# A change to a kernel

A Trainium2 kernel in Tile. Each change is traced through the code before it is run; then its result is given, and at the end why.

## The inputs

From the reference program:

~~~python
D_MODEL = 1024
BATCH = 1
SEQ = 1024
DEPTH = 1
CTX_LEN = 256
GRID_W = 64
HG_DK = 128
HG_DV = 128
HG_HEADS = (D_MODEL // 2) // HG_DV
ML_DK = 128
ML_DV = 128
ML_HEADS = (D_MODEL // 2) // ML_DV
HG_KW = HG_HEADS * HG_DK
HG_VW = HG_HEADS * HG_DV
ML_KW = ML_HEADS * ML_DK
ML_VW = ML_HEADS * ML_DV
MIX_WIDTH = HG_VW + ML_VW
HG_CHUNK = 32
ML_CHUNK = 64
CONV_K = 3
N_EXPERTS = 16
EC_CAPACITY = 2
EXPERT_FF = 1024
NORM_EPS = 1e-6
HG_Q = 0
HG_I = HG_Q + HG_KW
HG_G = HG_I + HG_VW
HG_FF = HG_G + HG_VW
ML_Q = HG_FF + 2 * HG_KW
ML_V = ML_Q + 2 * ML_KW
ML_O = ML_V + ML_VW
ML_GATES = ML_O + ML_VW
PROJ_OUT = ML_GATES + 4 * ML_HEADS
kernel_name = "hgrn2_mlstm_ec_moe_diffusion_block"
_drawn_inputs = setup_inputs
def setup_inputs(seed: int = 0) -> dict:
    key = jax.random.key(seed)
    ks = jax.random.split(key, 24)
    f32 = jnp.float32
    nrm = lambda k, shape, s: s * jax.random.normal(k, shape, f32)
    D = D_MODEL
    gate_base = jnp.stack([jnp.zeros((ML_HEADS,), f32), jnp.linspace(3.0, 6.0, ML_HEADS, dtype=f32)])
    ml_gate_b = (jnp.broadcast_to(gate_base, (DEPTH, 2, 2, ML_HEADS)) + nrm(ks[10], (DEPTH, 2, 2, ML_HEADS), 0.1)).reshape(DEPTH, 4 * ML_HEADS)
    return {
        "x": nrm(ks[0], (BATCH, SEQ, D), 1.0),
        "c": nrm(ks[1], (BATCH, D), 1.0),
        "ctx": nrm(ks[2], (BATCH, CTX_LEN, D), 1.0),
        "c_ctx": nrm(ks[3], (D,), 1.0),
        "ada_w": nrm(ks[4], (DEPTH, D, 6 * D), 0.5 * D ** -0.5),
        "ada_b": nrm(ks[5], (DEPTH, 6 * D), 0.02),
        "norm1_w": 1.0 + nrm(ks[6], (DEPTH, D), 0.02),
        "w_in": nrm(ks[7], (DEPTH, D, PROJ_OUT), D ** -0.5),
        "conv_w": nrm(ks[8], (DEPTH, CONV_K, CONV_K, 2 * ML_KW), 1.0 / CONV_K),
        "conv_b": nrm(ks[9], (DEPTH, 2 * ML_KW), 0.02),
        "hg_lb_logits": nrm(ks[11], (DEPTH + 1, 2, HG_KW), 0.5),
        "ml_gate_b": ml_gate_b,
        "hg_norm_w": 1.0 + nrm(ks[12], (DEPTH, HG_VW), 0.02),
        "ml_norm_w": 1.0 + nrm(ks[13], (DEPTH, ML_VW), 0.02),
        "w_out": nrm(ks[14], (DEPTH, MIX_WIDTH, D), MIX_WIDTH ** -0.5),
        "norm2_w": 1.0 + nrm(ks[15], (DEPTH, D), 0.02),
        "router_w": nrm(ks[16], (DEPTH, D, N_EXPERTS), D ** -0.5),
        "exp_w_gate": nrm(ks[17], (DEPTH, N_EXPERTS, D, EXPERT_FF), D ** -0.5),
        "exp_w_up": nrm(ks[18], (DEPTH, N_EXPERTS, D, EXPERT_FF), D ** -0.5),
        "exp_w_down": nrm(ks[19], (DEPTH, N_EXPERTS, EXPERT_FF, D), EXPERT_FF ** -0.5),
        "final_norm_w": 1.0 + nrm(ks[20], (D,), 0.02),
    }
def setup_inputs(seed=0):
    import zlib
    import numpy as np
    out = dict(_drawn_inputs(seed))
    spreads = {}
    factors = {'ctx': 4.72,
     'c_ctx': 4.098,
     'ada_b': 3.038,
     'norm1_w': 8.0,
     'conv_b': 64.0,
     'hg_lb_logits': 8.0,
     'hg_norm_w': 8.0,
     'ml_norm_w': 64.0,
     'norm2_w': 8.0,
     'final_norm_w': 8.555,
     'conv_w': 3.255}
    for name, (base, spread) in spreads.items():
        noise = np.random.default_rng([zlib.crc32(name.encode()), seed]).standard_normal(out[name].shape)
        drawn = base * np.exp(spread * noise) if base else spread * noise
        out[name] = __import__('jax').numpy.asarray(drawn.astype(out[name].dtype))
    for name, factor in factors.items():
        out[name] = (out[name] * factor).astype(out[name].dtype)
    return out
~~~

## The kernel

This version passes the check below. Parts that the changes do not touch are left out, as marked.

~~~python
from collections import deque
from contextlib import ExitStack
import concourse.bass as bass
import concourse.tile as tile
from concourse import mybir
from concourse._compat import with_exitstack
from concourse.masks import make_identity
F32 = mybir.dt.float32
F32R = mybir.dt.float32r
BF16 = mybir.dt.bfloat16
I32 = mybir.dt.int32
U32 = mybir.dt.uint32
U8 = mybir.dt.uint8
AF = mybir.ActivationFunctionType
OP = mybir.AluOpType
AX = mybir.AxisListType
P = 128
EPS = 1e-6
# ... lines 19 to 24 left out
def tile_hybrid_block(ctx, tc, x, c, cx, c_ctx, ada_w, ada_b, norm1_w, w_in, conv_w, conv_b,
# ... lines 26 to 31 left out
    V, S, G, T = nc.vector, nc.scalar, nc.gpsimd, nc.tensor
# ... lines 33 to 37 left out
    dram = ctx.enter_context(tc.tile_pool(name="dram", bufs=1, space=bass.MemoryType.DRAM))
# ... lines 39 to 45 left out
    d_g = dram.tile([4, 1024], F32, name="d_g")
# ... lines 47 to 49 left out
    def bank(tag, shape=(P, 512)):
        return psum.tile(list(shape), F32, name=tag, tag=tag, bufs={"mm": 4, "hg": 2, "ms": 2}[tag])
    const = ctx.enter_context(tc.tile_pool(name="const", bufs=1))
    upool = ctx.enter_context(ExitStack())
    up = upool.enter_context(tc.tile_pool(name="up", bufs=1, side="right"))
    wring = upool.enter_context(tc.tile_pool(name="wring", bufs=1, side="right"))
# ... lines 56 to 98 left out
    ident = const.tile([P, P], F32, name="ident")
    make_identity(nc, ident)
    ones = const.tile([P, P], F32, name="ones")
    V.memset(ones, 1.0)
    mhalf = const.tile([P, 16], F32, name="mhalf")
    V.memset(mhalf, -0.5)
    jj = pp.tile([P, P], I32, name="jj")
    G.iota(jj, pattern=[[0, P]], base=0, channel_multiplier=1)
    ii = pp.tile([P, P], I32, name="ii")
    G.iota(ii, pattern=[[1, P]], base=0, channel_multiplier=0)
    xx = pp.tile([P, P], I32, name="xx")
    V.tensor_tensor(xx, ii, jj, op=OP.bitwise_xor)
# ... lines 111 to 113 left out
        V.tensor_scalar(lmask[h], xx, float(h), None, op0=OP.is_ge)
    si = pp.tile([P, 80], I32, name="si")
    for d in range(2):
        sv = si[:, 40 * d:40 * d + 40].rearrange("p (h s) -> p h s", s=10)
        G.iota(sv[:, :, 0:2], pattern=[[2, 4], [1 - 2 * d, 2]], base=64 * d + 32 + d, channel_multiplier=0)
        G.iota(sv[:, :, 2:10], pattern=[[8, 4], [1 - 2 * d, 8]], base=64 * d + 7 * d, channel_multiplier=0)
# ... lines 120 to 124 left out
    V.tensor_scalar(cmask[:, 0, :], dd, 0.5, 1e30, op0=OP.add, op1=OP.mult)
    V.tensor_scalar(cmask[:, 1, :], dd, -1.0, 0.5, op0=OP.mult, op1=OP.add)
    V.tensor_scalar(cmask[:, 1, :], cmask[:, 1, :], 1e30, None, op0=OP.mult)
    def rsqrt(dst, src, n, by=1.0):
        V.tensor_scalar(dst, src, EPS, by, op0=OP.add, op1=OP.mult)
        G.tensor_tensor(dst, dst, mhalf[:, :n], op=OP.pow)
    pc_ = bank("ms")
    T.transpose(pc_[:, 0:16], crow, ident[:16, :16])
    csil = const.tile([P, 8, 2], F32, name="csil")
    sig = S.activation(csil, view(pc_, 0, [[1, 8], [8, 2]]), AF.Sigmoid)
    V.tensor_mul(csil, csil, view(pc_, 0, [[1, 8], [8, 2]]))
    pt = bank("ms")
    T.transpose(pt[:, 0:88], rows, ident[:88, :88])
    T.transpose(pt[:, 88:160], crows, ident[:72, :72])
    cols = const.tile([P, 160], F32, name="cols")
    S.copy(cols, pt[:, :160])
# ... lines 141 to 155 left out
    def make_u(k, which, ts, hi, lo):
        n = len(ts) * P
        pb = bank("mm")
        for q, t in enumerate(ts):
            T.transpose(pb[:, q * P:(q + 1) * P], xs[t][:, k * P:(k + 1) * P], ident)
# ... lines 161 to 165 left out
        else:
            V.tensor_scalar(u[:, :n], pb[:, :n], a, b, op0=OP.mult, op1=OP.add)
# ... lines 168 to 170 left out
    bb = lambda a: a.unsqueeze(2).to_broadcast([P, 2])
    halves = {}
    pending = {}
    def modulate(i):
# ... lines 175 to 178 left out
        pm = bank("hg")
        for k in range(8):
            T.matmul(pm[0:2, :256], csil[:, k, :], adas[i, k // 4][:, k % 4, :, :], start=(k == 0), stop=(k == 7))
        mr = pp.tile([2, 256], F32, name="mr", tag="mr", bufs=2)
        S.copy(mr, pm[0:2, :256])
        pt = bank("ms")
        for b in range(2):
            T.transpose(pt[:, 2 * b:2 * b + 2], mr[:, b * P:(b + 1) * P], ident[:2, :2])
        V.tensor_scalar(modB[:, i, :], pt[:, 0:2], adab[:, i:i + 1], None, op0=OP.add)
        V.tensor_scalar(modA[:, i, :], pt[:, 2:4], adab[:, 8 + i:9 + i], 1.0, op0=OP.add, op1=OP.add)
# ... lines 189 to 200 left out
    V.tensor_scalar(oml, lbt, -1.0, 1.0, op0=OP.mult, op1=OP.add)
    def wload(pieces, more=None):
        his, los = [], []
        for q in range(2):
# ... lines 205 to 209 left out
            for i in range(2):
                hi = wring.tile([P, 2, 272], F32R, name="whi", tag="whi", bufs=6)
                lo = wring.tile([P, 2, 272], F32R, name="wlo", tag="wlo", bufs=6)
                for src, cs in [(raw[:, 2 * i:2 * i + 2, :], slice(0, 256))] + ([(more[:, 4 * q + 2 * i:4 * q + 2 * i + 2, :], slice(256, 272))] if more is not None else []):
                    S.copy(hi[:, :, cs], src)
                    V.tensor_sub(lo[:, :, cs], src, hi[:, :, cs])
                his.append(hi), los.append(lo)
        return lambda k, a, b: (his[k // 2][:, k % 2, a:b], los[k // 2][:, k % 2, a:b])
    def wload1(pool, c0):
# ... lines 219 to 222 left out
        for i in range(2):
            hi = pool.tile([P, 4, P], F32R, name="vhi", tag="vhi", bufs=4)
            lo = pool.tile([P, 4, P], F32R, name="vlo", tag="vlo", bufs=4)
            S.copy(hi, raw[:, 4 * i:4 * i + 4, :])
            V.tensor_sub(lo, raw[:, 4 * i:4 * i + 4, :], hi)
            his.append(hi), los.append(lo)
# ... lines 229 to 235 left out
                    T.matmul(o, l, r[:, k, i * n:(i + 1) * n], start=(k == 0 and q == 0), stop=(k == 7 and q == 2))
    def tok(w, a, b, o, t, hi, lo):
        for k in range(8):
            wh, wl = w(k, a, b)
            ts = slice(t * P, (t + 1) * P)
            for q, (l, r) in enumerate(((hi, wh), (hi, wl), (lo, wh))):
                T.matmul(o, l[:, k, ts], r, start=(k == 0 and q == 0), stop=(k == 7 and q == 2))
    def ada_part(ac, i):
        for k in range(8):
            if k % 4 == 0:
# ... lines 246 to 254 stand in the diff
        T.matmul(pb[0:1, :256], ones[:, 0:1], ac, start=True, stop=True)
        br = wring.tile([P, 256], F32, name="gsg", tag="gsg", bufs=3)[0:1, :]
        load(br, ada_b[2048 + 256 * i:2304 + 256 * i].rearrange("(o n) -> o n", o=1))
        V.tensor_add(br, br, pb[0:1, :256])
        if g == 2:
            nr = wring.tile([P, 256], F32, name="gsg", tag="gsg", bufs=3)[0:1, :]
            load(nr, norm2_w[:, o:o + 256])
            V.scalar_tensor_tensor(br, br, 1.0, nr, op0=OP.add, op1=OP.mult)
        nc.scalar.dma_start(d_g[g:g + 1, o:o + 256], br)
    acs = []
    def ada_next(n=1):
        for _ in range(n):
            if acs and len(acs) < 17:
                ada_row(acs[-1], len(acs) - 1)
            acs.append(wring.tile([P, 256], F32, name="ac", tag="ac", bufs=2) if len(acs) < 16 else None)
            if acs[-1] is not None:
                ada_part(acs[-1], len(acs) - 1)
    def hg_f(pool, f, ps, d, h, sl):
        S.activation(f[:, d, sl], ps, AF.Sigmoid)
        V.tensor_scalar(f[:, d, sl], f[:, d, sl], oml[:, 4 * d + h:4 * d + h + 1], lbt[:, 4 * d + h:4 * d + h + 1],
                        op0=OP.mult, op1=OP.add)
    TOFF = {2: 0, 4: 512, 8: 768, 16: 896, 32: 960, 64: 992, 128: 1008}
    def hg_tree(pool, f, K, Q, qk, A, bufs=2):
# ... lines 278 to 281 left out
        def scores(h):
            pb = bank("hg", [P, 4, P])
            if h:
                kc = pool.tile([P, 512], F32, name="hgc", tag="hgc", bufs=2)
                S.copy(view(kc, 0, [[h, 2], [2 * h, 256 // h], [1, h]]), view(K, 0, [[512 + h, 2], [2 * h, 256 // h], [1, h]]))
            for cc in range(4):
                if h == 0:
                    T.matmul(pb[:, cc, :], qk[:, 1, cc * P:(cc + 1) * P], qk[:, 0, cc * P:(cc + 1) * P], start=True, stop=True)
                else:
                    pat = [[2 * h, P // (2 * h)], [512 + h, 2], [1, h]]
                    T.matmul(pb[:, cc, :], kc[:, cc * P:(cc + 1) * P], view(Q, cc * P, pat), start=True, stop=True)
            return pb
        if A is not None:
            S.copy(A, scores(0))
        h = 1
        while h < P:
            t, o, n = level(h)
            if A is not None:
                V.copy_predicated(A, lmask[h].unsqueeze(1).to_broadcast([P, 4, P]), scores(h))
# ... lines 301 to 311 left out
    def hg_u(pool, K, vslice, U, blocks=((0, 4), (0, 4))):
        for d, (c0, c1) in enumerate(blocks):
            pk = bank("ms", [P, 4, P])
            for cc in range(c0, c1):
                T.transpose(pk[:, cc, :], K[:, d, cc * P:(cc + 1) * P], ident)
            kt = pool.tile([P, 4, P], F32, name="hgk", tag="hgk", bufs=1)
            S.copy(kt[:, c0:c1, :], pk[:, c0:c1, :])
# ... lines 319 to 321 left out
            S.copy(U[:, c0:c1, d, :], pu[:, c0:c1, :])
    def step(out_, prev, decay, u):
        V.scalar_tensor_tensor(out_, prev, decay, u, op0=OP.mult, op1=OP.add)
    def ml_gates(pool):
        mk = lambda name: pool.tile([P, P], F32, name=name)
        gi, gf = mk("gi"), mk("gf")
        for t, dst in enumerate((gi, gf)):
            G.memset(dst, 0.0)
# ... lines 330 to 340 left out
        S.activation(fc, fc, AF.Exp, scale=-1.0)
        S.activation(fc, fc, AF.Ln, bias=ones[:, 0:1])
        V.scalar_tensor_tensor(fc, gf, 0.0, fc, op0=OP.min, op1=OP.subtract)
        V.tensor_tensor_scan(pc, rst, fc, 0.0, op0=OP.mult, op1=OP.add)
        V.tensor_tensor_scan(rev(rc), rev(rs2), rev(fc), 0.0, op0=OP.mult, op1=OP.add)
# ... lines 346 to 354 left out
        V.tensor_tensor_scan(cm[d0], zero[d0], g[d0], -1e30, op0=OP.add, op1=OP.max)
        V.tensor_tensor_scan(rev(cm[d1]), rev(zero[d1]), rev(g[d1]), -1e30, op0=OP.add, op1=OP.max)
# ... lines 357 to 368 left out
        hs = lambda t: t.rearrange("p (h s) -> p h s", s=10)
        V.tensor_add(s0, F_, L_)
        V.tensor_add(s1, C_, L_)
        V.tensor_tensor(hs(s1)[:, :, 0:1], hs(s0)[:, :, 0:1], hs(s1)[:, :, 0:1], op=OP.max)
        V.memset(hs(s0)[:, :, 0:1], -1e30)
        V.tensor_tensor_scan(ma, s0, s1, 0.0, op0=OP.add, op1=OP.max)
        mu, mL = out_[:, 0:80], out_[:, 80:160]
        V.tensor_copy(mu, F_)
        V.tensor_add(hs(mu)[:, :, 1:10], hs(F_)[:, :, 1:10], hs(ma)[:, :, 0:9])
# ... lines 378 to 382 left out
        mcol, mtmp, M = pool.tile([P, 1], F32, name="gmcol"), pool.tile([P, 80], F32, name="gmtmp"), mk("gM")
        V.tensor_mul(mtmp, mm[:, 0:80], perm)
        V.tensor_reduce(mcol, mtmp, axis=AX.X, op=OP.add)
        V.tensor_scalar(M, cm, mcol, None, op0=OP.max)
        V.tensor_add(b, b, M)
        V.tensor_scalar(M, M, -1.0, None, op0=OP.mult)
        for d in range(2):
            load(d_nm[4 * d:4 * d + 4].rearrange("h (c i) -> (h c) i", i=P), M[64 * d:64 * d + 32])
        pt = bank("ms")
        T.transpose(pt[:, 0:128], g, ident)
        T.transpose(pt[:, 128:256], b, ident)
# ... lines 394 to 408 left out
    def ml_k_tok(pool, ksrc, wk_c, shared=True):
        pk = bank("ms", [P, 4, P])
        for h in range(4):
            T.transpose(pk[:, h, :], ksrc(h), ident)
# ... lines 413 to 419 left out
    def ml_u(kt, v1c):
        us = []
        for hp in range(2):
# ... lines 423 to 426 left out
            us.append(pu)
        return us
    def silu2(dst, acc):
        S.activation(dst, acc, AF.Tanh)
        V.scalar_tensor_tensor(dst, dst, 1.0, acc, op0=OP.add, op1=OP.mult)
    kcp = cA.tile([P, 4, 258], F32, name="kcp")
    G.memset(kcp, 0.0)
    v1c = cA.tile([P, 2, 4, 129], F32, name="v1c")
    G.memset(v1c[:, :, :, 128:129], 1.0)
# ... lines 436 to 439 left out
    def gate_rows(pb, n, t, dst):
        if t % 4 == 0:
            gts[n] = cA.tile([P, 4, 16], F32, name="gtok", tag="gtok", bufs=2)
        S.copy(gts[n][:, t % 4, :], pb[:, 256:272])
        if t % 4 == min(n, 4) - 1:
            pt = bank("ms")
            m = (t % 4 + 1) * P
            for q in range(t % 4 + 1):
                T.transpose(pt[0:16, q * P:(q + 1) * P], gts[n][:, q, :], ident)
# ... lines 449 to 451 left out
    def x_steps():
        for hf in range(2):
            ts = range(4 * hf, 4 * hf + 4)
            norm_rows(list(ts))
            yield
            for k in range(8):
                make_u(k, 0, ts, uh[:, k, 512 * hf:512 * hf + 512], ul[:, k, 512 * hf:512 * hf + 512])
# ... lines 459 to 466 left out
    for j, c0 in enumerate(jobs):
# ... lines 468 to 471 left out
        for q in range(2):
# ... lines 473 to 480 left out
            elif j < 6:
                S.copy(kcp[:, 2 * (j - 4) + q, 1:257], pb[:, :256])
            else:
                if j == 6:
                    gate_rows(pb, 2, q, d_gxc)
                S.copy(cv[:, q, 256 * (j - 6):256 * (j - 6) + 256], pb[:, :256])
# ... lines 487 to 491 left out
    for _ in xst:
        pass
    prep.close()
    S0 = const.tile([P, 2, 4, P], F32, name="S0", tag="S0", bufs=1)
# ... lines 496 to 505 left out
    def hg_vx(w, hf):
        for t in range(8):
            pb = bank("mm")
            tok(w, 0, 256 if hf else 272, pb[:, :256 if hf else 272], t, uh, ul)
            if hf == 0:
                gate_rows(pb, 8, t, d_gx)
            S.copy(hv[:, t, 256 * hf:256 * hf + 256], pb[:, :256])
    with tc.tile_pool(name="cml", bufs=1) as ap_:
        with tc.tile_pool(name="chg", bufs=1) as cg:
            def c_tree(hp):
                K = cg.tile([P, 2, 512], F32, name="cK", tag="cK", bufs=1)
                V.tensor_scalar(K, fs[hp], -1.0, 1.0, op0=OP.mult, op1=OP.add)
# ... lines 518 to 520 left out
                for q in range(2):
                    h = 2 * hp + q
                    step(S0[:, 0, h, :], U[:, 2 * q, 0, :], dec(0, 2 * q + 1), U[:, 2 * q + 1, 0, :])
                    step(S0[:, 1, h, :], U[:, 2 * q + 1, 1, :], dec(1, 2 * q), U[:, 2 * q, 1, :])
# ... lines 525 to 528 left out
            for h in range(4):
                pad = kcp[:, h, :]
                acc = ap_.tile([P, 256], F32, name="cacc", tag="cacc", bufs=2)
                V.tensor_scalar(acc, pad[:, 0:256], tapw(3, 4 + h), convb[:, 4 + h:5 + h], op0=OP.mult, op1=OP.add)
                for t in (4, 5):
                    V.scalar_tensor_tensor(acc, pad[:, t - 3:t + 253], tapw(t, 4 + h), acc, op0=OP.mult, op1=OP.add)
# ... lines 535 to 539 left out
            for hf in range(2):
                for t in range(2):
                    pb = bank("mm")
                    tok(ahead, 0, 256, pb[:, :256], t, ch, cl)
                    S.copy(v1c[:, t, 2 * hf:2 * hf + 2, 0:128], pb[:, :256].rearrange("p (h v) -> p h v", h=2))
                if hf == 0:
                    ahead = wload([(ML_V + 256, 256)])
        with tc.tile_pool(name="cst", bufs=1) as cs_:
            for d in (1, 0):
                a, z = (0, 1) if d == 0 else (1, 0)
                kts = [ml_k_tok(cs_, lambda h: kc_[:, h, cc * P:(cc + 1) * P], wkc[:, cc, d], False) for cc in range(2)]
                for hp, u in enumerate(ml_u(kts[a], v1c[:, a])):
                    S.copy(mlc[:, d, 2 * hp:2 * hp + 2, :], u)
# ... lines 553 to 558 left out
    dump("S0", lambda o: o.rearrange("d h k v -> k d h v"), S0)
    cpool.close()
    hgr = const.tile([P, 8, 4], F32, name="hgr")
    with tc.tile_pool(name="hgp", bufs=1) as hp_:
        tl = lambda name, shape, bufs: hp_.tile([P] + shape, F32, name=name, tag=name, bufs=bufs)
        fw = {}
        for h in range(4):
# ... lines 566 to 569 left out
            F = [tl("hgf", [2, 512], 2) for _ in range(2)]
            QK = [tl("hgqk", [2, 512], 2) for _ in range(2)]
            for d in range(2):
                pf = [bank("mm"), bank("mm")]
                feat(w, d * P, (d + 1) * P, pf, uh, ul)
                for hf in range(2):
                    hg_f(hp_, F[hf], pf[hf], d, h, slice(0, 512))
            pq = [bank("mm"), bank("mm")]
            feat(wq, (h % 2) * P, (h % 2 + 1) * P, pq, uh, ul)
            for hf in range(2):
                S.activation(QK[hf][:, 1, :], pq[hf], AF.Sigmoid)
                V.tensor_mul(QK[hf][:, 0, :], QK[hf][:, 1, :], pq[hf])
            Qs, As, Us, decs = [], [], [], []
            for hf in range(2):
                f, qk = F[hf], QK[hf]
                K, Q = tl("hgK", [2, 512], 2), tl("hgQ", [2, 512], 3)
                A, U = tl("hgA", [4, P], 3), tl("hgU", [4, 2, P], 3)
                V.tensor_scalar(K, f, -1.0, 1.0, op0=OP.mult, op1=OP.add)
                G.tensor_add(qk[:, 1, :], K[:, 0, :], K[:, 1, :])
                V.tensor_mul(Q, qk[:, 0, :].unsqueeze(1).to_broadcast([P, 2, 512]), view(f, 512, [[-512, 2], [1, 512]]))
                dec = hg_tree(hp_, f, K, Q, qk, A)
                hg_u(hp_, K, lambda cc: hv[:, 4 * hf + cc, h * P:(h + 1) * P], U, ((0, 4 - hf), (1 - hf, 4)))
                Qs.append(Q), As.append(A), Us.append(U), decs.append(dec)
            def st(d, cc):
                return S0[:, d, h, :] if cc < 0 or cc > 7 else Us[cc // 4][:, cc % 4, d, :]
# ... lines 595 to 598 left out
            for hf in range(2):
                po = bank("ms", [P, 4, P])
                for c4 in range(4):
                    cc = 4 * hf + c4
                    ts = slice(c4 * P, (c4 + 1) * P)
                    T.matmul(po[:, c4, :], As[hf][:, c4, :], hv[:, cc, h * P:(h + 1) * P], start=True, stop=False)
                    T.matmul(po[:, c4, :], Qs[hf][:, 1, ts], st(0, cc - 1), start=False, stop=False)
                    T.matmul(po[:, c4, :], Qs[hf][:, 0, ts], st(1, cc + 1), start=False, stop=True)
                ob = tl("hgo", [4, P], 1)
                for c4 in range(4):
                    S.activation(ob[:, c4, :], po[:, c4, :], AF.Square, scale=KSCALE,
                                 accum_out=hgr[:, 4 * hf + c4, h:h + 1])
                S.copy(ob, po)
                load(d_hg[4 * hf:4 * hf + 4, :, h * P:(h + 1) * P].rearrange("c p v -> p c v"), ob)
        def out_gate(gi, hf, w, ts):
            for t in ts:
                if gi == 0 and t % 4 == 3:
                    ada_next()
                pb = bank("mm")
                tok(w, 0, 256, pb[:, :256], t, uh, ul)
                sg = wring.tile([P, 256], F32, name="gsg", tag="gsg", bufs=3)
                if gi:
                    S.activation(sg, pb[:, :256], AF.Tanh, scale=0.5)
                else:
                    S.activation(sg, pb[:, :256], AF.Sigmoid)
                    V.tensor_mul(sg, sg, pb[:, :256])
                load(d_go[t][:, 512 * gi + 256 * hf:512 * gi + 256 * hf + 256], sg)
        for hf in range(2):
            out_gate(0, hf, wload([(HG_G + 256 * hf, 256)]), range(8))
    V.tensor_scalar(hgr, hgr, EPS, None, op0=OP.add)
    G.tensor_tensor(hgr, hgr, mhalf[:, 0:1].unsqueeze(2).to_broadcast([P, 8, 4]), op=OP.pow)
    hvpool.close()
    if dbg and "hg" in dbg:
        nc.sync.dma_start(dbg["hg"], d_hg.rearrange("c p v -> (c p) v"))
    if stop == "hg":
        return
    tk = ctx.enter_context(tc.tile_pool(name="tk", bufs=1))
    tkr = tk.tile([P, 1024], F32, name="tkr", tag="tkr", bufs=1)
    aff = tkr[:, 0:256].rearrange("p (a b c) -> p a b c", a=2, b=4)
    V.memset(aff, 0.0)
    affS, srt = (tkr[:, 256 * i:256 * i + 256].rearrange("p (a b) -> p a b", a=2) for i in (1, 2))
    srw, sorts = [tkr[:, 768:896], tkr[:, 896:1024], tk.tile([P, P], F32, name="srw")], []
    pos = const.tile([P, 8, 32], F32, name="lm", tag="lm", bufs=1)
    pay = tk.tile([P, 8, 16, 5], BF16, name="pay")
    last = tk.tile([P, 2], F32, name="last")
    slot = tk.tile([P, P], F32, name="slot")
    G.iota(slot, pattern=[[1, P]], base=-999, channel_multiplier=0, allow_small_or_imprecise_dtypes=True)
# ... lines 646 to 648 left out
    with tc.tile_pool(name="tki", bufs=1) as ti:
        pi, fi, m31 = (ti.tile([P, P], I32, name=n) for n in ("pi", "fi", "m31"))
        G.iota(pi, pattern=[[0, P]], base=0, channel_multiplier=1)
        G.iota(fi, pattern=[[1, P]], base=0, channel_multiplier=0)
        G.iota(m31, pattern=[[0, P]], base=31, channel_multiplier=0)
        before = ti.tile([P, P], BF16, name="before")
        V.tensor_tensor(before, fi, pi, op=OP.is_gt)
        V.tensor_tensor(pi, pi, fi, op=OP.bitwise_xor)
        V.tensor_tensor(pi, pi, m31, op=OP.bitwise_and)
        V.tensor_scalar(same, pi, 0.0, None, op0=OP.is_equal)
        V.tensor_mul(low, same, before)
        V.tensor_sub(other, same, ident)
    def sort(dst, src, n, w=P):
# ... lines 662 to 667 left out
        sorts.append(dst)
# ... lines 669 to 687 left out
    def affinities(a, b):
        pt = bank("ms")
        T.transpose(pt[:32 * (b - a), :P], aff[:, 1, a:b].rearrange("p s e -> p (s e)"), ident)
        S.copy(affS[32 * a:32 * b, 1, :], pt[:32 * (b - a), :P])
# ... lines 692 to 694 left out
    for i in range(4):
        vp = mlp.tile([P, 2, 4, 129], F32, name=f"v{i}", tag=f"v{i}", bufs=1)
        G.memset(vp[:, :, :, 128:129], 1.0)
# ... lines 698 to 704 left out
    for p_ in pads:
        G.memset(p_, 0.0)
    def conv(r):
        w = wload1(cvp, ML_Q + P * r)
        pb = [bank("mm"), bank("mm")]
        feat(w, 0, P, pb, uh, ul)
        pad = pads[r % 2]
        for hf in range(2):
            S.copy(view(pad, 66 + 520 * hf, [[65, 8], [1, 64]]), pb[hf].rearrange("p (r c) -> p r c", c=64))
        acc = cvp.tile([P, 16, 64], F32, name="cacc", tag="cacc", bufs=2)
        tap = lambda t: view(pad, 65 * (t // 3) + t % 3, [[65, 16], [1, 64]])
        S.activation(acc, tap(4), AF.Identity, bias=convb[:, r:r + 1], scale=tapw(4, r))
        for t in (3, 5):
            one = cvp.tile([P, 16, 64], F32, name="cone", tag="cone", bufs=2)
            S.mul(one, tap(t), tapw(t, r))
            G.tensor_add(acc, acc, one)
        for t in (0, 1, 2, 6, 7, 8):
            V.scalar_tensor_tensor(acc, tap(t), tapw(t, r), acc, op0=OP.mult, op1=OP.add)
# ... lines 723 to 725 left out
    def ml_v(w, hf, ts):
        for t in ts:
            pb = bank("mm")
            tok(w, 0, 256, pb[:, :256], t, uh, ul)
            S.copy(v1[t][:, 2 * hf:2 * hf + 2, 0:128], pb[:, :256].rearrange("p (h v) -> p h v", h=2))
# ... lines 731 to 735 left out
    def back_u(cc):
        prev = Sbs[-1]
        Sb = tp("Sb", [4, 129], 2)
        for hp, u in enumerate(ml_u(kts.pop(cc), v1[cc])):
# ... lines 740 to 743 left out
        Sbs.append(Sb)
# ... lines 745 to 757 left out
    def bcast(t, src):
        load(t, bass.AP(tensor=src.tensor, offset=src.offset, ap=[[0, P], [1, 1024]]))
        return t
    raws, free, tags = [], deque(), {}
    ew = [w for e in range(17) for w in (((e_gate[e], e_up[e]) if e < 16 else ()) + ((e_down[e - 1],) if e else ()))]
    nraw = iter((i, w.rearrange("(p k) f -> p k f", k=8), k) for i, w in enumerate(ew) for k in range(8))
    def raw_load(n=1):
        for _ in range(n):
            nx = next(nraw, None)
            if nx:
                raw = free.popleft()
                i, w, k = nx
                if i < 47:
                    for q, r in enumerate(raw):
                        load(r, w[:, k, 1024 // len(raw) * q:1024 // len(raw) * (q + 1)])
                elif len(raw) > 1:
                    for q, r in enumerate(raw):
                        load(r, w[:, 2 * (k % 4) + q, 512 * (k // 4):512 * (k // 4) + 512])
                else:
                    load(raw[0].rearrange("p (b f) -> p b f", b=2), w[:, 2 * (k % 4):2 * (k % 4) + 2, 512 * (k // 4):512 * (k // 4) + 512])
                raws.append(raw)
    def take(n):
        raw = next((r for r in free if len(r) == n), free[0])
        free.remove(raw)
# ... lines 782 to 784 left out
    def take_r():
        raw = next(r for r in free if id(r) in tags)
        free.remove(raw)
        return tb(tags[id(raw)], [1024], 1, F32R)
    pairs = []
    def split_w():
        raw, (wh, wl) = raws.pop(0), pairs[0]
        pairs.append(pairs.pop(0))
        for i, r in enumerate(raw):
            cs = slice(1024 // len(raw) * i, 1024 // len(raw) * (i + 1))
            S.copy(wh[:, cs], r)
            V.tensor_sub(wl[:, cs], r, wh[:, cs])
        free.append(raw)
        raw_load()
# ... lines 799 to 802 left out
    def scores(cc):
        qk, MB = tl("qkx", [8, P], 2), tl("MB", [8, P], 2)
        load(qk, d_qk[cc])
        load(MB, bass.AP(tensor=d_nm.tensor, offset=d_nm.offset + cc * P, ap=[[0, P], [1024, 8], [1, P]]))
        pq = bank("hg", [P, 4, P])
        for h in range(4):
            T.matmul(pq[:, h, :], qk[:, 4 + h, :], qk[:, h, :], start=True, stop=True)
        E = tl("E", [2, 4, P], 2)
        for d in range(2):
            for h in range(4):
                S.activation(E[:, d, h, :], MB[:, 4 * d + h, :], AF.Identity, bias=gT[:, cc, d, h:h + 1])
            V.tensor_tensor(E[:, d], E[:, d], cmask[:, d, :].unsqueeze(1).to_broadcast([P, 4, P]), op=OP.min)
        S.activation(E, E, AF.Exp)
        G.tensor_add(MB, MB, mu_b[:, cc].rearrange("p d h -> p (d h)").unsqueeze(2).to_broadcast([P, 8, P]))
        S.activation(MB, MB, AF.Exp)
        for d in range(2):
            V.scalar_tensor_tensor(E[:, d], pq, KSCALE, E[:, d], op0=OP.mult, op1=OP.mult)
            V.tensor_mul(MB[:, 4 * d:4 * d + 4, :], qk[:, 0:4, :], MB[:, 4 * d:4 * d + 4, :])
        kt = ml_k_tok(blk, lambda h: qk[:, 4 + h, :], wkx[:, cc, 0], False) if cc < 7 else None
        return E, MB, kt
    def outputs(cc, E, MB, kt):
        prev = sf[-1]
        if cc < 7:
            sb = tl("sb", [4, 129], 2)
            load(sb.rearrange("p h v -> p (h v)"), d_sb[cc + 1])
        else:
            sb = mlc[:, 1]
        if cc < 7:
            nxt = tp("Sb", [4, 129], 2)
            for hp, u in enumerate(ml_u(kt, v1[cc])):
                for q in range(2):
                    h = 2 * hp + q
                    step(nxt[:, h, :], prev[:, h, :], wsx[:, cc, 0, h:h + 1], u[:, q, :])
            sf.append(nxt)
        den = tp("den", [4, 2], 2)
        hsum = tl("hsum", [4, P], 2)
        for h in range(4):
            pn = bank("mm")[:, :258].rearrange("p (d v) -> p d v", d=2)
            for d in range(2):
                s_ = (prev, sb)[d][:, h, :]
                T.matmul(pn[:, d, :], E[:, d, h, :], v1[cc][:, h, :], start=True, stop=False)
                T.matmul(pn[:, d, :], MB[:, 4 * d + h, :], s_, start=False, stop=True)
            S.activation(den[:, h, :], pn[:, :, 128], AF.Abs)
            V.tensor_max(den[:, h, :], den[:, h, :], emn[:, cc, :, h])
            V.reciprocal(den[:, h, :], den[:, h, :])
            S.mul(hsum[:, h, :], pn[:, 0, :128], den[:, h, 0:1])
            V.scalar_tensor_tensor(hsum[:, h, :], pn[:, 1, :128], den[:, h, 1:2], hsum[:, h, :], op0=OP.mult, op1=OP.add)
        if dbg and "ml" in dbg:
            nc.sync.dma_start(dbg["ml"][cc * P:(cc + 1) * P].rearrange("p (h v) -> p h v", h=4), hsum)
        return hsum
    def normed(hsum):
        r4, bst, mv, nb = tl("r4", [4], 2), tl("bst", [4, 6], 2), tl("mv", [4, 2], 2), tl("nb", [4], 2)
        for h in range(4):
            V.bn_stats(bst[:, h, :], hsum[:, h, :])
            V.bn_aggr(mv[:, h, :], bst[:, h, :])
        rsqrt(r4, mv[:, :, 1], 4, 4.0)
        V.scalar_tensor_tensor(nb, mv[:, :, 0], -1.0, r4, op0=OP.mult, op1=OP.mult)
        for h in range(4):
            S.activation(hsum[:, h, :], hsum[:, h, :], AF.Identity, bias=nb[:, h:h + 1], scale=r4[:, h:h + 1])
        return hsum
    def mixed(cc, hsum):
        hg, go = tp("kin", [4, P], 2), tb("go", [8, P], 2)
        load(hg, d_hg[cc].rearrange("p (h v) -> p h v", h=4))
# ... lines 866 to 874 stand in the diff
                T.transpose(pt[:, k, :], mix[:, 4 * q + k, :], ident)
            S.copy(mh[:, 4 * q:4 * q + 4, :], pt)
            V.tensor_sub(ml_[:, 4 * q:4 * q + 4, :], pt, mh[:, 4 * q:4 * q + 4, :])
        return mh, ml_
    def mixer(cc, mh, ml_):
        row = slice(cc * P, (cc + 1) * P)
        xm = tb("xm", [1024], 2)
        load(xm, x[row])
        for hf in range(2):
            cs = slice(512 * hf, 512 * hf + 512)
            pb = bank("mm")
# ... lines 886 to 892 stand in the diff
    def logits(xm):
        xT = tb("xT", [8, P])
        for q in range(2):
            pt = bank("ms", [P, 4, P])
            for k in range(4):
                T.transpose(pt[:, k, :], view(xm, 4 * q + k, [[8, P]]), ident)
# ... lines 899 to 908 stand in the diff
        vt = tb("vt", [1024])
        S.activation(vt, xm, AF.Square, scale=1.0 / 32, accum_out=r2)
        rsqrt(r2, r2, 1)
        V.scalar_tensor_tensor(vt, xm, r2, A2b, op0=OP.mult, op1=OP.mult)
        G.tensor_add(vt, vt, B2b)
        kept["v"] = load(d_v[row], vt)
        if dbg and "xm" in dbg:
# ... lines 916 to 925 stand in the diff
        V.tensor_scalar(lg, lg, sm_, None, op0=OP.mult)
    wors, sc = {}, {}
# ... lines 928 to 933 stand in the diff
        if isinstance(what, int):
            conv(what)
        elif what == "M":
# ... lines 937 to 942 stand in the diff
            sc[int(what[1])] = scores(int(what[1]))
        elif what == "O0":
            sc[0] = outputs(0, *sc[0])
        elif what == "L0":
            sc[0] = normed(sc[0])
        elif what[0] == "k":
            back_k(int(what[1]))
        elif what[0] == "u":
            back_u(int(what[1]))
        else:
            piece("vo".index(what[0]) * 2 + int(what[1]), int(what[2]), int(what[3]))
    upool.close()
    mpb = ctx.enter_context(tc.tile_pool(name="mpb", bufs=1, side="right"))
    woh, wol = [], []
    for k in range(8):
# ... lines 958 to 970 stand in the diff
        V.scalar_tensor_tensor(wol[k], wor, onw[:, k:k + 1], woh[k], op0=OP.mult, op1=OP.subtract)
        if k + 3 < 8:
            load_wo(k + 3)
    rw = part(tb("xT", [8, P])).rearrange("p (a e) -> p a e", e=16)[:, 0:8]
# ... lines 975 to 1001 stand in the diff
            V.tensor_scalar(mods, mods, -1.0, None, op0=OP.mult)
            V.tensor_tensor(rwb, rw, mods[:, 0, :].unsqueeze(2).to_broadcast([P, 8, 16]), op=OP.mult)
            V.tensor_tensor(rwa, rw, mods[:, 1, :].unsqueeze(2).to_broadcast([P, 8, 16]), op=OP.mult)
# ... lines 1005 to 1011 stand in the diff
        if cc == 5:
            pt = bank("ms")
            T.transpose(pt[:, :P], aff[:, 0].rearrange("p s e -> p (s e)"), ident)
            S.copy(affS[:, 0, :], pt[:, :P])
            sort(srt[:, 0, :], affS[:, 0, :], P)
            best = merge(srt[:, 0, :], (64, 32), tmp)
        if cc == 6:
            r_ = lambda n, sh: tl(n, sh, 2, F32R)
            sl = [part(r_("qkx", [8, P])) if i % 3 == 0 else part(r_("MB", [8, P])) if i % 3 == 1 else
                  r_("E", [2, 4, P]).rearrange("p a b c -> p (a b c)") for i in range(6)]
            sl += [flat3(mlp.tile([P, 2, 4, 129], F32R, name="v3", tag="v3", bufs=1)),
                   flat3(const.tile([P, 2, 4, 129], F32R, name="mlc", tag="mlc", bufs=1))]
            pairs.extend((sl[2 * i], sl[2 * i + 1]) for i in range(4))
            early = [split_w() for _ in range(4)]
            affinities(0, 2)
            sort(srt[:, 1, :], affS[:, 1, :], 64)
            b2 = merge(srt[:, 1, :], (32,), tmp)
            best = top(32, best[:32], b2[:32], tmp[2])
    for k in range(8):
        for n in ("wh", "wl"):
            free.append([tb(f"{n}{k}", [1024])])
            tags[id(free[-1])] = f"{n}{k}"
# ... lines 1034 to 1045 stand in the diff
    s7, t7 = srt[:, 0, :], srt[:, 1, :]
    for h in range(2):
        first = (S.copy if h else V.tensor_copy)(s7[64 * h:64 * h + 64, 0:64], pt[0:64, 64 * h:64 * h + 64])
    if dbg and "aff" in dbg:
        for t in range(8):
            nc.sync.dma_start(dbg["aff"][:, t * P:(t + 1) * P], affS[32 * (t % 4):32 * (t % 4) + 16, t // 4, :])
    sort(t7, s7[:, 0:64], P, 64)
    V.tensor_copy(tmp[0][2][0:64, 0:64], t7[64:P, 0:64])
    m = tmp[0][:2]
    a, b = t7[0:64, 0:64], view(tmp[0][2][0:64], 63, [[-1, 64]])
# ... lines 1056 to 1060 left out
    tau = tb("tau", [1])
# ... lines 1062 to 1064 left out
    (gt, eq), (sg_, se) = ((t[:, 0:2], t[:, 2:4]) for t in (tp("kin", [4, P], 2) for _ in range(2)))
    one2 = ones[:, 0:1].to_broadcast([P, 256])
    V.tensor_scalar(gt, affS, tau, None, op0=OP.is_gt)
    V.tensor_scalar(eq, affS, tau, None, op0=OP.is_equal)
    V.tensor_tensor_scan(flat(sg_), one2, flat(gt), 0.0, op0=OP.mult, op1=OP.add)
    V.tensor_tensor_scan(flat(se), one2, flat(eq), 0.0, op0=OP.mult, op1=OP.add)
    cnt = tb("cnt", [3], 1, BF16)
# ... lines 1072 to 1076 left out
    T.matmul(pt[:, 1:3], same, cnt[:, 0:1].to_broadcast([P, 2]), start=False, stop=False)
    T.matmul(pt[:, 2:3], other, cnt[:, 1:2], start=False, stop=True)
    off = tb("off", [3])
    V.tensor_scalar(off, pt[:, 0:3], -1000.0, None, op0=OP.add)
    V.scalar_tensor_tensor(gt, sg_, off[:, 0:1], gt, op0=OP.add, op1=OP.mult)
    for q in range(2):
        V.scalar_tensor_tensor(eq[:, q, :], se[:, q, :], off[:, 1 + q:2 + q], eq[:, q, :], op0=OP.add, op1=OP.mult)
    found = [V.tensor_add(gt, gt, eq)]
    pt = bank("ms")
    for q in range(2):
        T.transpose(pt[:, q * P:(q + 1) * P], gt[:, q, :], ident)
    placed = S.copy(pos, pt[:, 0:256].rearrange("p (a b) -> p a b", b=32))
    av = aff.rearrange("p q s e -> p (q s) e")[:, :, 0:16]
    rest = tb("lt", [P], 2).rearrange("p (a e) -> p a e", e=16)
    with tc.issue_after(first.ins):
        S.copy(pay[:, :, :, 0], av)
        V.tensor_sub(rest, av, pay[:, :, :, 0])
        S.copy(pay[:, :, :, 1], rest)
        V.tensor_sub(pay[:, :, :, 2], rest, pay[:, :, :, 1])
    G.iota(pay[:, :, :, 3], pattern=[[0, 8], [0, 16]], base=0, channel_multiplier=1, allow_small_or_imprecise_dtypes=True)
    G.iota(pay[:, :, :, 4], pattern=[[P, 8], [0, 16]], base=0, channel_multiplier=0, allow_small_or_imprecise_dtypes=True)
    def pick(e):
        oh = blk.tile([P, 8, P], BF16, name="mkt", tag="mkt", bufs=2)
        with tc.issue_after(found[-1].ins):
            V.tensor_tensor(oh, slot.unsqueeze(1).to_broadcast([P, 8, P]), pos[:, :, e:e + 1].to_broadcast([P, 8, P]), op=OP.is_equal)
# ... lines 1102 to 1104 left out
        got = tb("got", [5], 2)
        S.copy(got, ps[:, 0:5])
        found.append(V.tensor_add(idx[:, e:e + 1], got[:, 3:4], got[:, 4:5]))
        if e > 13:
            V.tensor_add(last[:, e - 14:e - 13], got[:, 3:4], got[:, 4:5])
        V.tensor_reduce(gate[:, e:e + 1], got[:, 0:3], axis=AX.X, op=OP.add)
    if stop == "top":
# ... lines 1112 to 1114 left out
        idg = tb("idg", [16])
# ... lines 1116 to 1119 left out
    xg = tb("vt", [1024])
    xh, xl = (tb(n, [8, P], 1, F32R) for n in ("xT", "mix"))
    def split_t(src, hi, lo):
        for q in range(2):
            pt = bank("ms", [P, 4, P])
            for k in range(4):
                T.transpose(pt[:, k, :], view(src, 4 * q + k, [[8, P]]), ident)
            S.copy(hi[:, 4 * q:4 * q + 4, :], pt)
            V.tensor_sub(lo[:, 4 * q:4 * q + 4, :], pt, hi[:, 4 * q:4 * q + 4, :])
    def weight():
        if early:
            return early.pop(0)
# ... lines 1132 to 1140 left out
    def down(e):
        po = [bank("hg"), bank("hg")]
        prod(hh, hl, po)
        for j in range(2):
            cs = slice(512 * j, 512 * j + 512)
            V.scalar_tensor_tensor(y[:, cs], po[j], gate[:, e:e + 1], g2b[j], op0=OP.mult, op1=OP.mult)
    def scatter(e):
        G.indirect_dma_start(out=d_acc, out_offset=bass.IndirectOffsetOnAxis(ap=idx[:, e:e + 1], axis=0),
                             in_=y, in_offset=None, compute_op=OP.add)
    def gather(e):
        G.indirect_dma_start(out=xg, out_offset=None, in_=d_v,
# ... lines 1152 to 1154 left out
    free.append([const.tile([P, 2, 4, P], F32, name="S0", tag="S0", bufs=1).rearrange("p a b c -> p (a b c)")])
    free.append([flat(tp("kin", [4, P], 2)) for _ in range(2)])
    free.append([tk.tile([P, 1024], F32, name="tkr", tag="tkr", bufs=1)])
    raw_load(3)
# ... lines 1159 to 1161 left out
    for e in range(16):
# ... lines 1163 to 1167 left out
        if e == 0:
            hh, hl = (tb(n, [8, P], 1, F32R) for n in ("mh", "ml"))
            hb, y = (part(tb("go", [8, P], 2)) for _ in range(2))
            for j in range(2):
                g2b.append(part(tl("hsum", [4, P], 2)))
                load(g2b[j], bass.AP(tensor=d_g.tensor, offset=d_g[3].offset + 512 * j, ap=[[0, P], [1, 512]]))
# ... lines 1174 to 1177 left out
        if e == 15:
# ... lines 1179 to 1182 left out
            G.iota(toks, pattern=[[1, 512]], base=0, channel_multiplier=0, allow_small_or_imprecise_dtypes=True)
            ohs = [take_r() for _ in range(2)]
# ... lines 1185 to 1187 left out
        for j in range(2):
            cs = slice(512 * j, 512 * j + 512)
            S.activation(hb[:, cs], pg[j], AF.Silu)
            V.tensor_mul(hb[:, cs], hb[:, cs], pu[j])
# ... lines 1192 to 1197 left out
    for i in range(8):
        accs.append(take(1))
        load(accs[i], d_acc[P * i:P * i + P])
    ys = [[part(tb(n, [8, P], 1, F32R)) for n in ("xT", "mix")]]
    ys += [[[r[:, 512 * j:512 * j + 512] for j in range(2)] for r in (take_r(), take_r())]]
    S.copy(ys[0][0], y)
    G.tensor_sub(ys[0][1], y, ys[0][0])
    sq = tb("sq", [2, 8])
# ... lines 1206 to 1211 left out
    for j in range(2):
        cs = slice(512 * j, 512 * j + 512)
        po = bank("hg")
# ... lines 1215 to 1220 left out
        V.scalar_tensor_tensor(y[:, cs], po, gate[:, 15:16], g2b[j], op0=OP.mult, op1=OP.mult)
        S.copy(ys[1][0][j], y[:, cs])
        V.tensor_sub(ys[1][1][j], y[:, cs], ys[1][0][j])
# ... lines 1224 to 1234 left out
    for t in range(9):
        if t < 8:
            added(t)
        if t:
            a, r = accs[t - 1], tb("fr", [1], 4)
            V.tensor_scalar(r, sq[:, 0, t - 1:t], sq[:, 1, t - 1:t], EPS, op0=OP.add, op1=OP.add)
            pw = G.tensor_tensor(r, r, mhalf[:, :1], op=OP.pow)
        if t < 8:
            with tc.issue_after(pw.ins) if t > 5 else ExitStack():
                G.tensor_mul(accs[t][:, 0:512], accs[t][:, 0:512], fwb[0])
# ... lines 1245 to 1251 left out
def kernel(**inputs):
# ... lines 1253 to 1259 left out
    for name in _INS:
        a = _np.ascontiguousarray(inputs[name])
        arrays[f"in_{name}_dram"] = a
        args.append(nc.dram_tensor(f"in_{name}_dram", a.shape, _mybir.dt.from_np(a.dtype), kind="ExternalInput").ap())
    for i, (shape, dtype) in enumerate(_OUTS):
        dt = _mybir.dt.from_np(_np.dtype(dtype))
        args.append(nc.dram_tensor(f"out_{i}_dram", shape, dt, kind="ExternalOutput").ap())
# ... lines 1267 to 1270 left out
~~~

## The check

Each version is built for the chip and then run in the instruction-level simulator with its race detector on. The run must end, and the outputs must be finite and agree with the reference within bounds. A version can fail by a data race, a semaphore race, a deadlock, NaN or inf, wrong values, a read of memory that it has not written, or a refusal by the build. The simulator fills memory that was never written with NaN and refuses most reads of bytes that still belong to an earlier tile. Tile gives a tile its slot at its first write; tiles of one tag take their slots in the order in which the code first writes them, while other ready work may be reordered; a deadlock over slots is found when the kernel is built.

## Change 1, to the kernel above

~~~diff
--- before.py
+++ after.py
@@ -246,9 +246,9 @@
                 a2 = wring.tile([P, 4, 256], F32, name="wraw", tag="wraw", bufs=3)
                 load(a2, aw[:, k:k + 4, 2048 + 256 * i:2304 + 256 * i])
             if k == 0:
-                V.tensor_scalar(ac, a2[:, 0, :], csil[:, 0, 0:1], None, op0=OP.mult)
+                G.tensor_scalar(ac, a2[:, 0, :], csil[:, 0, 0:1], None, op0=OP.mult)
             else:
-                V.scalar_tensor_tensor(ac, a2[:, k % 4, :], csil[:, k, 0:1], ac, op0=OP.mult, op1=OP.add)
+                G.scalar_tensor_tensor(ac, a2[:, k % 4, :], csil[:, k, 0:1], ac, op0=OP.mult, op1=OP.add)
     def ada_row(ac, i):
         g, o = divmod(i * 256, 1024)
         pb = bank("hg")
@@ -866,9 +866,9 @@
         load(go, d_go[cc].rearrange("p (h v) -> p h v", h=8))
         mix = tb("mix", [8, P], 1)
         for h in range(4):
-            V.scalar_tensor_tensor(mix[:, h, :], hg[:, h, :], hgr[:, cc, h:h + 1], go[:, h, :], op0=OP.mult, op1=OP.mult)
+            G.scalar_tensor_tensor(mix[:, h, :], hg[:, h, :], hgr[:, cc, h:h + 1], go[:, h, :], op0=OP.mult, op1=OP.mult)
         V.scalar_tensor_tensor(mix[:, 4:8, :], go[:, 4:8, :], 1.0, hsum, op0=OP.add, op1=OP.mult)
-        mh, ml_ = tb("mh", [8, P], 1, F32R), tb("ml", [8, P], 1, F32R)
+        mh, ml_ = mixT[cc % 2]
         for q in range(2):
             pt = bank("ms", [P, 4, P])
             for k in range(4):
@@ -886,7 +886,6 @@
             for k in range(8):
                 for q, (l, r) in enumerate(((mh, woh), (mh, wol), (ml_, woh))):
                     T.matmul(pb, l[:, k, :], r[k][:, cs], start=(k == 0 and q == 0), stop=(k == 7 and q == 2))
-            V.tensor_mul(pb, pb, g1b[:, cs])
             V.tensor_add(xm[:, cs], xm[:, cs], pb)
         load(d_acc[row], xm)
         return xm
@@ -899,10 +898,8 @@
             S.copy(xT[:, 4 * q:4 * q + 4, :], pt)
         pl = bank("hg")
         for k in range(8):
-            T.matmul(pl[0:16, 0:P], rwa[:, k, :], xT[:, k, :], start=(k == 0), stop=(k == 7))
-        lt = tb("lt", [P], 2)
-        S.copy(lt[0:16, :], pl[0:16, 0:P])
-        return pl, lt
+            T.matmul(pl[:, 0:16], xT[:, k, :], rwa[:, k, :], start=(k == 0), stop=(k == 7))
+        return pl
     def router(cc, xm):
         row = slice(cc * P, (cc + 1) * P)
         r2 = tb("r2", [1], 2)
@@ -916,10 +913,9 @@
             nc.sync.dma_start(dbg["xm"][row], xm)
             nc.sync.dma_start(dbg["v"][row], vt)
         return r2
-    def affinity(cc, r2, pl, lt):
-        T.transpose(pl[:, P:P + 16], lt[0:16, :], ident[:16, :16])
+    def affinity(cc, r2, pl):
         lg, mx, sm_ = aff[:, cc // 4, cc % 4, 0:16], tb("mx", [1]), tb("sm", [1])
-        V.scalar_tensor_tensor(lg, pl[:, P:P + 16], r2, cb, op0=OP.mult, op1=OP.add)
+        V.scalar_tensor_tensor(lg, pl[:, 0:16], r2, cb, op0=OP.mult, op1=OP.add)
         V.tensor_reduce(mx, lg, axis=AX.X, op=OP.min)
         S.activation(lg, lg, AF.Exp, scale=-1.0, bias=mx, accum_out=sm_)
         V.reciprocal(sm_, sm_)
@@ -928,6 +924,7 @@
     def load_wo(k):
         wors[k] = tl("wor", [1024], 3)
         load(wors[k], w_out[k * P:(k + 1) * P, :])
+        G.tensor_mul(wors[k], wors[k], g1b)
     ORD = (5, 4, "v004", 6, "v044", 7, "v104", 0, "v144", "k7", 1, "u7", "k6", "k5", "u6", "k4", 2, "u5", 3,
            "o004", "u4", "k3", "o044", "u3", "k2", "u2", "o104", "k1", "M", "u1", "S0", "O0", "L0", "S1", "o144")
     for what in ORD:
@@ -937,6 +934,7 @@
             conv_.close()
             mpa = ctx.enter_context(tc.tile_pool(name="mpa", bufs=1))
             tl = tile_in(mpa)
+            g1b = bcast(tl("g1b", [1024]), d_g[0])
             for k in range(3):
                 load_wo(k)
         elif what[0] == "S":
@@ -958,13 +956,8 @@
         for l, n in ((woh, "wh"), (wol, "wl")):
             l.append(mpb.tile([P, 1024], F32R, name=f"{n}{k}", tag=f"{n}{k}", bufs=1))
     tb = tile_in(mpb)
-    def first():
-        if isinstance(sc[0], tuple):
-            sc[0] = outputs(0, *sc[0])
-        if "L0" not in ORD:
-            sc[0] = normed(sc[0])
-        return mixed(0, sc.pop(0))
-    mx_ = first()
+    mixT = [(tb("mh", [8, P], 1, F32R), tb("ml", [8, P], 1, F32R))]
+    mx = {0: mixed(0, sc.pop(0))}
     for k in range(8):
         wor = wors[k]
         S.mul(woh[k], wor, onw[:, k:k + 1])
@@ -975,27 +968,25 @@
     load(rw, router_w.rearrange("(p k) e -> p k e", k=8))
     mods, cb = tb("mods", [2, 8]), tb("cb", [16])
     load(mods, d_g[1:3].rearrange("g (p k) -> p g k", k=8))
-    g1b = bcast(tb("g1b", [1024]), d_g[0])
     xm, rt = None, None
-    free.extend([tl("wor", [1024], 3)] for _ in range(3))
+    mixT.append([tl("wor", [1024], 3, F32R).rearrange("p (a b) -> p a b", b=P) for _ in range(2)])
+    free.append([tl("wor", [1024], 3)])
     def old(n):
         free.append([flat3(mlp.tile([P, 2, 4, 129], F32, name=f"v{n}", tag=f"v{n}", bufs=1))])
     tops = const.tile([P, 2, 4, P], F32, name="S0", tag="S0", bufs=1).rearrange("p a b c -> p (a b) c")
     tmp = [[tops[:, i] for i in (0, 1, 6)], [tops[:, i] for i in (2, 3, 7)], [tops[:, i] for i in (4, 5, 6)]]
+    sc[2] = scores(2)
+    hs = {1: normed(outputs(1, *sc.pop(1)))}
     for cc in range(8):
+        prev_xm, xm = xm, mixer(cc, *mx.pop(cc))
+        if cc < 5:
+            sc[cc + 3] = scores(cc + 3)
+        if cc < 7:
+            mx[cc + 1] = mixed(cc + 1, hs.pop(cc + 1))
         if cc < 6:
-            sc[cc + 2] = scores(cc + 2)
-        if cc < 7:
-            hsum = outputs(cc + 1, *sc.pop(cc + 1))
-        prev_xm, xm = xm, mixer(cc, *mx_)
-        if 0 < cc < 7:
-            rt = router(cc - 1, prev_xm), *logits(prev_xm)
-        if cc < 7:
-            mx_ = mixed(cc + 1, normed(hsum))
-        if 0 < cc < 7:
-            affinity(cc - 1, *rt)
-        if cc == 6:
-            r6 = router(6, xm)
+            hs[cc + 2] = normed(outputs(cc + 2, *sc.pop(cc + 2)))
+        if cc:
+            affinity(cc - 1, router(cc - 1, prev_xm), logits(prev_xm))
         if cc == 0:
             B2b, A2b = (bcast(tb(n, [1024]), d_g[i]) for i, n in ((1, "B2b"), (2, "A2b")))
             rwa, rwb = tb("rwa", [8, 16]), tb("lt", [P], 2).rearrange("p (a e) -> p a e", e=16)
@@ -1005,7 +996,7 @@
             pb = bank("hg")
             T.matmul(pb[:, 0:P], ones, rwb.rearrange("p k e -> p (k e)"), start=True, stop=True)
             V.tensor_reduce(cb, view(pb, 0, [[1, 16], [16, 8]]), axis=AX.X, op=OP.add)
-            raw_load(3)
+            raw_load(1)
         if cc in (1, 3, 5):
             old(cc // 2)
             raw_load(1)
@@ -1034,12 +1025,11 @@
     for n, pool in (("Sb", blk), ("sb", mpa)):
         free.append([flat(tile_in(pool)(n, [4, 129], 2))[:, :512] for _ in range(2)])
     raw_load(18)
-    p6, p7 = logits(prev_xm), logits(xm)
-    r7 = router(7, xm)
-    free.extend([tb(n, [1024], m)] for n, m in (("g1b", 1), ("A2b", 1), ("B2b", 1), ("xm", 2)))
+    affinity(7, router(7, xm), logits(xm))
+    free.extend([tb(n, [1024], m)] for n, m in (("A2b", 1), ("B2b", 1), ("xm", 2)))
+    free.extend([tl("wor", [1024], 3)] for _ in range(2))
+    free.append([tl("g1b", [1024])])
     raw_load(4)
-    affinity(6, r6, *p6)
-    affinity(7, r7, *p7)
     if stop in ("ml", "mid"):
         return
     pt = affinities(2, 4)
~~~

### Trace

1. Hunks in order.
 - `ada_part`: both instructions move from V to G. They touch `a2` (tag wraw), `csil` and `ac` (tag ac, bufs 2).
 - `mixed`: the product with `hgr` moves to G, and `mh, ml_` come from `mixT[cc % 2]`.
 - `mixer`: the g1b product leaves PSUM.
 - `logits`: the operands swap, the output becomes `pl[:, 0:16]`, and `lt` goes.
 - `affinity`: the transpose goes.
 - `load_wo`: gains `G.tensor_mul(wors[k], wors[k], g1b)`.
 - "M": loads `g1b` into mpa.
 - `first()` goes, and `mixT` and `mx` arrive.
 - Two "wor" tiles become `mixT[1]`, and one goes to `free`.
 - The token loop is reordered.
 - `raw_load(3)` becomes `raw_load(1)`.
 - The tail `free.extend` calls change.

2. Is the g1 fold equal in value? Old: pb[:, cs] times g1b[:, cs] after the sum over k. New: each `wors[k]` holds w_out rows 128k to 128k+127, with output columns on the free axis, times `g1b`, which is the same row on every partition. Then `S.mul(woh[k], wor, onw[:, k:k + 1])` and `wol[k] = wor*onw - woh` split the scaled weight. A column factor commutes with the sum over rows. All k pass through `load_wo`: 0 to 2 in "M", 3 to 7 by `load_wo(k + 3)`. Values agree.

3. Is d_g[0] written before "M" reads it? Row 0 needs i = 0 to 3, and `ada_next` writes row i one call after its part, so five calls are needed. `out_gate(0, ...)` makes calls at t = 3 and 7 for two hf, so four calls. The fifth lies in lines left out, inside conv or piece. The full loop text of ORD is visible in the printed kernel and holds no call. Rows up to d_g[1:3] must be out by the end of ORD for `load(mods, ...)`. The exact place of row 3 cannot be settled; "M" comes after all eight convs and nine of the ten `u`, `v` and early `o` groups, so a late fifth call looks unlikely.

4. `mixT` by hand. `mixed(0)` writes mixT[0] (tags mh, ml), when the list has one entry and 0 % 2 = 0. Trip 0: `mixer(0)` reads it; `mixed(1)` writes mixT[1], appended before the loop. Trip 1: `mixer(1)` reads mixT[1]; `mixed(2)` writes mixT[0], whose readers in `mixer(0)` are earlier in the code. Trip 7: `mixer(7)` reads mixT[1]. These are ordinary tiles whose write-after-read Tile orders. The shape [1024] rearranged with b=128 gives [P, 8, 128], matching `mh[:, 4 * q:4 * q + 4, :]`.

5. Slots of "wor", bufs 3. wors[5..7] are last read in the `wol` loop. The next three first writes are mixT[1] hi and lo in `mixed(1)`, then the `free` tile at trip 0's `raw_load(1)`, later in the code. Two more come after the loop, in the last raw loads. They need slots whose last readers are the matmuls of `mixer(7)`, already emitted. No cycle shows.

6. Token loop. scores(2) precedes outputs(1), so E, MB and qkx hold 1 and 2. Trip 0: scores(3) after outputs(1), then outputs(2). Trip 4: scores(7), then outputs(6). Trip 5: outputs(7). At most two live against bufs 2. hsum: hs[1] is consumed by mixed(1) before outputs(2). At cc == 6 new tiles under qkx, MB, E, v3 and mlc follow the last outputs. `old(n)` at cc = 1, 3, 5 frees v0, v1, v2 after outputs up to 3, 5 and 7.

7. xm has bufs 2. Trip cc holds xm(cc) and xm(cc-1); the latter is last read by `logits(prev_xm)` in that trip, so `mixer(cc+1)` finds its slot.

8. Logits: `T.matmul(pl[:, 0:16], xT[:, k, :], rwa[:, k, :])` computes xT.T @ rwa, tokens by experts, which is what `lg` needs directly. rwa and cb are written in trip 0, and the first affinity is trip 1. At cc = 5, aff for chunks 0 to 3 exists; at cc = 6 affinity(5) precedes `affinities(0, 2)`; 6 and 7 precede `affinities(2, 4)`.

9. Free list. Start: 1 tile, raw_load(1), then three by `old`, so four raws; `split_w` four times pops, appends and reloads one each. Then 16 wh/wl plus 2 make `raw_load(18)` exact. Tail: 3 + 2 + 1 = 6 tiles, `raw_load(4)` leaves two. Three more are appended, and `raw_load(3)` runs. Total 31 buffers, as before, in FIFO rotation. The last eight loads sit at positions 0 to 7 of the ring, four of which are now tagged; of the other twelve tagged ones, eight go to the `take(1)` of `accs` and four to `take_r`. Nothing empties.

10. Space: mpa gains 4 KiB while `up` and `wring` still stand on the right, and mpb loses 4 KiB only after `upool.close()`. The total cannot be formed from the printed lines.

11. Are the three new G instructions legal? No operand is in PSUM: a2, csil, ac, hg, go, hgr and mix are all SBUF. Engine support is the other half. The Trainium skill's GPSIMD page names memset, tensor_copy, tensor_tensor and iota for that engine, and does not mention a fused scalar_tensor_tensor with a pointer scalar there. Its two-input note concerns speed only. The printed code is informative. Conv offloads taps 3 and 5 as `S.mul(one, tap(t), tapw(t, r))` and then `G.tensor_add(acc, acc, one)`, with an extra tile "cone", although one fused G instruction would serve. `rsqrt` raises to -0.5 by `G.tensor_tensor(dst, dst, mhalf[:, :n], op=OP.pow)` with a constant tile. Every other printed G compute line is of tensor_tensor kind. The change adds `G.tensor_scalar` and two `G.scalar_tensor_tensor`, of a class the code went out of its way to avoid. That stays open and leans toward a refusal when the instruction is lowered for the Pool engine.

12. If the engine takes them, Tile supplies the waits between Pool instructions that reuse `ac`. The eight fused steps read only their own partitions, so the values would stand.

13. Weighing: the data flow, slots, indices and values close. Left open are the engine form of step 11, the 4 KiB of step 10 and the unseen ada call of step 3. The first would be met at build, before any run. For a pass, the riskiest new access is `mixT[1]` over the wor slots, closed by the last reads in the `wol` loop. The forecast is that the build likely refuses the fused scalar instruction on G, with a pass the next most likely outcome.

Verdict before the run: the build refuses it (chance of passing: 42 in 100).

### Result

The version was refused by the build.

~~~text
ValueError: I-2220: Engine Pool is invalid for TensorScalarPtr instruction. Must be DVE. A scalar_tensor_tensor runs only on the Vector engine (DVE), and the compiler refuses the program. Use nc.vector.scalar_tensor_tensor
  line 1258, in kernel: tile_hybrid_block(tc, *args)
  line 569, in tile_hybrid_block: ada_next(2 if h > 1 else 1)
  line 271, in ada_next: ada_part(acs[-1], len(acs) - 1)
  line 251, in ada_part: G.scalar_tensor_tensor(ac, a2[:, k % 4, :], csil[:, k, 0:1], ac, op0=OP.mult, op1=OP.add)
~~~

## Trying a fix

Step 11 found it. The refused TensorScalarPtr on Pool is line 251's `G.scalar_tensor_tensor`, reached from lines 569 and 271; `mixed` repeats the slip. Line 249's `G.tensor_scalar` was accepted. Each fused product should become a G scalar product and a G tensor product or sum.

~~~diff
--- before.py
+++ after.py
@@ -249,5 +249,6 @@
                 G.tensor_scalar(ac, a2[:, 0, :], csil[:, 0, 0:1], None, op0=OP.mult)
             else:
-                G.scalar_tensor_tensor(ac, a2[:, k % 4, :], csil[:, k, 0:1], ac, op0=OP.mult, op1=OP.add)
+                G.tensor_scalar(a2[:, k % 4, :], a2[:, k % 4, :], csil[:, k, 0:1], None, op0=OP.mult)
+                G.tensor_add(ac, ac, a2[:, k % 4, :])
     def ada_row(ac, i):
         g, o = divmod(i * 256, 1024)
@@ -867,5 +868,6 @@
         mix = tb("mix", [8, P], 1)
         for h in range(4):
-            G.scalar_tensor_tensor(mix[:, h, :], hg[:, h, :], hgr[:, cc, h:h + 1], go[:, h, :], op0=OP.mult, op1=OP.mult)
+            G.tensor_scalar(mix[:, h, :], hg[:, h, :], hgr[:, cc, h:h + 1], None, op0=OP.mult)
+            G.tensor_mul(mix[:, h, :], mix[:, h, :], go[:, h, :])
         V.scalar_tensor_tensor(mix[:, 4:8, :], go[:, 4:8, :], 1.0, hsum, op0=OP.add, op1=OP.mult)
         mh, ml_ = mixT[cc % 2]
~~~

Both fused forms are gone from G, and the work stays there. Each slice of `a2` is read once after its load, so scaling it in place loses nothing, and no tile is added. Every operand is in SBUF on the same partitions, and Tile orders the pairs. The refusal came before the later hunks were built, so the 4 KiB that `g1b` adds to mpa and the reordered loop remain the main risks. A pass is more likely than not. Chance of passing: 72 in 100.

The patched version passed the check.

The patched version passed in the simulator and was not run on a chip. The patch cures the fault for the check: the refused form is gone from `G` and the work stays there. It gives up no part of the change, only the fusion, so two instructions replace one, and `a2` is now overwritten. The two pairs were not tested apart. The run also bears out the space and the reordered loop. No further place to mend shows.

## Why change 1 failed

The rule comes from the message: "A scalar_tensor_tensor runs only on the Vector engine (DVE)". It concerns the form of the instruction, so operands held in SBUF do not help. Before the change both calls stood on `V`, where the form is legal. The refusal of the call in `mixed`, which is traced later, was likely but was not run.

On a chip. The build refuses this version, so no program exists and nothing reaches a chip.

The trace in hindsight. Step 11 decided it, by inference from the code's habits. It lumped in `G.tensor_scalar`, which raised nothing and stays on `G` in the patched version.

False steps. Step 2, "pb[:, cs]": the old line multiplies the whole of `pb` by `g1b[:, cs]`. Step 3, "inside conv or piece": the traceback shows `ada_next(2 if h > 1 else 1)`, ahead of `out_gate`; the guess rested on left-out lines. Step 3, "nine of the ten": of the v, u and early o entries, 4 + 6 + 3 = 13 of 14 precede "M". Step 11, "one fused G instruction would serve": the message refuses that form on Pool. Step 11, "Every other printed G compute line is of tensor_tensor kind": `G.iota` and `G.memset` are printed too. Step 11, "the three new G instructions": the diff adds a fourth G line, `G.tensor_mul(wors[k], wors[k], g1b)`, which is of tensor_tensor kind. Step 12, "eight fused steps": seven, `k` = 1 to 7.

The patch leaves `g1b` in mpa, `mixT` and the token loop as the change made them, and the patched version passed, so the doubts of steps 3 and 10 close.

To carry over. When elementwise work is moved from Vector to Pool, check each instruction form, not only its operands' memory: by this message `scalar_tensor_tensor` is refused on Pool, while `tensor_scalar`, `tensor_add` and `tensor_mul` on SBUF operands built there.
